# A change to a kernel

A Trainium2 kernel in raw Bass. Each change is traced through the code before it is run; then its result is given, and at the end why.

## The inputs

From the reference program:

~~~python
D_MODEL = 1024
BATCH = 1
SEQ = 512
DEPTH = 2
N_MIXERS = 2
ROPE_THETA = 10000.0
EPS = 1e-6
Q_BLOCK = 128
NEG_INF = -1e30
MAX_POS_OFFSET = 1024
DA_HEAD_DIM = 64
DA_HEADS = D_MODEL // (2 * DA_HEAD_DIM)
MLA_HEADS = 16
MLA_NOPE = 64
MLA_ROPE = 32
MLA_V = 64
MLA_Q_RANK = 384
MLA_KV_RANK = 256
N_GROUPS = 4
EXPERTS_PER_GROUP = 8
TOP_K = 2
EXPERT_FF = 256
kernel_name = "hybrid_diffattn_mla_hmoe_adaln"
~~~

The reference program's inputs, by name, type and shape:

~~~text
x: float32 [1, 512, 1024]
c: float32 [1, 1024]
positions: int32 [1, 512]
ada_w: float32 [2, 1024, 6144]
ada_b: float32 [2, 6144]
norm_mix: float32 [2, 1024]
norm_ffn: float32 [2, 1024]
da_w_qkv: float32 [1, 1024, 3072]
da_q_norm: float32 [1, 64]
da_k_norm: float32 [1, 64]
da_lambda_q1: float32 [1, 64]
da_lambda_k1: float32 [1, 64]
da_lambda_q2: float32 [1, 64]
da_lambda_k2: float32 [1, 64]
da_subln: float32 [1, 128]
da_w_o: float32 [1, 1024, 1024]
mla_w_in: float32 [1, 1024, 672]
mla_q_a_norm: float32 [1, 384]
mla_kv_a_norm: float32 [1, 256]
mla_w_uq: float32 [1, 384, 1536]
mla_w_ukv: float32 [1, 256, 2048]
mla_q_nope_norm: float32 [1, 64]
mla_q_pe_norm: float32 [1, 32]
mla_k_nope_norm: float32 [1, 64]
mla_k_pe_norm: float32 [1, 32]
mla_w_o: float32 [1, 1024, 1024]
moe_w_group: float32 [2, 1024, 4]
moe_b_group: float32 [2, 4]
moe_w_router: float32 [2, 1024, 32]
moe_b_router: float32 [2, 4, 8]
moe_w1: float32 [2, 4, 8, 1024, 256]
moe_w3: float32 [2, 4, 8, 1024, 256]
moe_w2: float32 [2, 4, 8, 256, 1024]
~~~

## The kernel

This version passes the check below. Parts that the changes do not touch are left out, as marked.

~~~python
import math
from contextlib import ExitStack
import concourse.bass as bass
from concourse import mybir
F32 = mybir.dt.float32
I32 = mybir.dt.int32
ALU = mybir.AluOpType
ACT = mybir.ActivationFunctionType
AX = mybir.AxisListType
P = 128
D = 1024
S = 512
T = S // P
C = D // P
# ... lines 15 to 19 left out
NOPE, ROPE, VD = 64, 32, 64
QK = NOPE + ROPE
MLA_H = 16
QR, KVR = 384, 256
QRC, KVC = QR // P, KVR // P
# ... lines 25 to 32 stand in the diff
NR = G + E
UNIT = 2048
# ... lines 35 to 40 stand in the diff
PI_B = 0.0019350051879882812
PI_C = TWO_PI - PI_A - PI_B
class Chain:
    def __init__(self, eng, sem):
        self.eng, self.sem, self.n = eng, sem, 0
    def link(self, instruction):
        self.n += 1
        instruction.then_inc(self.sem, 1)
        self.eng.wait_ge(self.sem, self.n)
def wait(eng, sem, value):
    if isinstance(value, int) and value <= 0:
        return
    eng.wait_ge(sem, value)
def ada_after(n):
    before = AHEAD + sum(2 if m % 3 < 2 else 1 for m in range(n))
# ... lines 56 to 82 left out
def build(nc, A, inv_da, inv_mla, out):
    stack = ExitStack()
    with stack:
        enter = stack.enter_context
        def sb(name, shape, dt=F32):
            return enter(nc.sbuf_tensor(name, shape, dt))
        sems = {}
        def sem(name):
            if name not in sems:
                sems[name] = enter(nc.semaphore("s_" + name))
            return sems[name]
        mod_d = nc.dram_tensor("mod_d", [2, 6 * D], F32)
        xn_d = [nc.dram_tensor(f"xn_d{l}", [S, D], F32) for l in range(2)]
        y_d = [nc.dram_tensor(f"y_d{l}", [2 * S, D], F32) for l in range(2)]
        tab_d = [nc.dram_tensor(f"tab_d{l}", [NSLOT, 1], I32) for l in range(2)]
        ring = sb("ring", [P, RING, UNIT])
        X = sb("X", [P, T, D])
        RA = sb("RA", [P, 4096])
        RH = sb("RH", [P, 4096])
        RV = sb("RV", [P, 4096])
        RQK = sb("RQK", [P, RING * UNIT])
        SCR = sb("SCR", [P, 4096])
        PS = sb("PS", [P, 3072])
        GM = sb("GM", [P, D])
        GF = sb("GF", [P, D])
        MR = sb("MR", [P, NH])
        ident = sb("ident", [P, P])
# ... lines 110 to 112 left out
        WGR = sb("WGR", [P, C, NR])
        RT = sb("RT", [P, T, 4, ROPE])
        small = sb("small", [P, 1088])
        idx = sb("idx", [P, 2, NPAIR], I32)
# ... lines 117 to 123 stand in the diff
            n = math.prod(shape)
            v = small[:, bump[0]:bump[0] + n]
            bump[0] += n
            assert bump[0] <= 1088
            if len(shape) == 2:
                return v.rearrange("p (a b) -> p a b", a=shape[0])
            if len(shape) == 3:
                return v.rearrange("p (a b c) -> p a b c", a=shape[0], b=shape[1])
            return v
        MODC = sm(2, 4, C)
        NRM = sm(2, 2, C)
        GC = sm(4, C)
        cc = sm(C)
# ... lines 137 to 146 left out
        lam = sm(4)
        subc = sm(1)
        qnc, knc = sm(1), sm(1)
        qan, kvan = sm(QRC), sm(KVC)
# ... lines 151 to 160 stand in the diff
            v = region[:, at:at + math.prod(shape)]
            if len(shape) == 2:
                return v.rearrange("p (a b) -> p a b", a=shape[0])
            if len(shape) == 3:
                return v.rearrange("p (a b c) -> p a b c", a=shape[0], b=shape[1])
            if len(shape) == 4:
                return v.rearrange("p (a b c d) -> p a b c d", a=shape[0], b=shape[1], c=shape[2])
            return v
# ... lines 169 to 171 left out
        OT = view(RA, 0, C, S)
# ... lines 173 to 186 left out
        xgT = [view(RV, 2048 + 1024 * b, C, P) for b in range(2)]
        ysb = [view(PS, 1024 * b, D) for b in range(2)]
        sil = view(PS, 2048, FF)
        hid = view(PS, 2048 + FF, 2, P)
        hidT = view(PS, 2048 + 2 * FF, 2, P)
        YP = [view(RH, 0, 2, D), view(RH, 2048, 2, D), view(RA, 0, 2, D), view(RA, 2048, 2, D)]
        bank = [ring, RQK[:, :].rearrange("p (s n) -> p s n", s=RING)]
        PB = [enter(nc.psum_tensor(f"PB{n}", [P, NH], F32)) for n in range(8)]
# ... lines 195 to 212 left out
        w1 = [A["moe_w1"][l].rearrange("g e (p c) f -> (g e) p (c f)", c=C) for l in range(2)]
        w3 = [A["moe_w3"][l].rearrange("g e (p c) f -> (g e) p (c f)", c=C) for l in range(2)]
        w2 = [A["moe_w2"][l].rearrange("g e (p c) d -> (g e) p (c d)", c=FF // P) for l in range(2)]
        def slots(l):
            return [(first_slot[l] + k) % RING for k in range(6)]
        block = enter(nc.Block())
        @block.sync
        def _(sp):
            def stream(l):
                for src, k, slot, held in plan[l]:
                    if held:
                        sp.wait_ge(sem(held[0]), held[1])
                    cols = src.shape[-1]
                    dst = ring[:, slot, 0:k * cols].rearrange("p (k n) -> p k n", k=k)
                    sp.dma_start(dst, src).then_inc(s_w[slot], 16)
            def experts(l, b, free, e0, e1, arrive):
                for k, (w, e) in enumerate(((w1, e0), (w1, e1), (w3, e0), (w3, e1), (w2, e0), (w2, e1))):
                    free(k)
                    src = w[l][bass.ds(e, 1)].rearrange("a p n -> p (a n)")
                    sp.dma_start(bank[b][:, slots(l)[k], :], src).then_inc(arrive(k), 16)
            def main(l, i, b):
                def free(k):
                    if isinstance(i, int) and i == 0:
                        if b == 0:
                            name, value = moe_holder[l][slots(l)[k]]
                            sp.wait_ge(sem(name), value)
                        if b == 1:
                            sp.wait_ge(sem("sc"), 32 * (l + 1))
                    else:
                        sp.wait_ge(sem(f"{'aby'[k // 2]}{l}"), 2 * i + b - 1)
                experts(l, b, free, 4 * i + 2 * b, 4 * i + 2 * b + 1,
                        lambda k: s_w[RING * b + slots(l)[k]])
            for l in range(2):
# ... lines 246 to 248 left out
                with sp.Fori(1, PAIRS // 2) as i:
                    for b in range(2):
# ... lines 251 to 262 stand in the diff
            sp.wait_ge(sem("out"), 16 * T)
        @block.tensor
        def _(pe):
            mm = nc.tensor.matmul
# ... lines 267 to 269 left out
                return ring[:, slot, :]
            def ada(u):
# ... lines 272 to 282 stand in the diff
                for t in range(T):
                    pe.wait_ge(sem("xn"), 4 * k + t + 1)
                    for c in range(C):
                        last = nc.tensor.transpose(PB[c][:, t * P:(t + 1) * P], XN[:, t, c * P:(c + 1) * P], ident[:, :])
# ... lines 287 to 364 left out
                        pe.wait_ge(sem("on"), t + 1)
# ... lines 366 to 384 left out
            def route(l):
# ... lines 386 to 394 left out
                M = view(SCR, 256, T, E)
                for t in range(T):
                    for k in range(t + 1):
                        mm(PB[1][:, t * E:(t + 1) * E], (tri if k == t else ones)[:, :], M[:, k, :], start=k == 0, stop=k == t)
# ... lines 399 to 405 stand in the diff
                for c in range(C):
                    last = nc.tensor.transpose(PB[c % 2][:, (c // 2) * P:(c // 2 + 1) * P], xg[b][:, c * P:(c + 1) * P], ident[:, :])
                last.then_inc(sem(f"xt{l}"), 1)
                arrived(0)
                pe.wait_ge(sem(f"xA{l}"), n + 1)
                pe.wait_ge(sem(f"xD{l}"), n + 1)
                for m, (o, done, read) in enumerate(((PB[2], "a", "sil"), (PB[3], "b", "hid"))):
                    if m:
# ... lines 414 to 422 stand in the diff
                for c in range(2):
                    last = nc.tensor.transpose(PB[4][:, c * P:(c + 1) * P], hid[:, c, :], ident[:, :])
# ... lines 425 to 437 stand in the diff
                    def arrived(m):
# ... lines 439 to 445 stand in the diff
                    for b in range(2):
# ... lines 447 to 456 stand in the diff
                def turn(t):
                    pe.wait_ge(sem("ln"), t + 1)
# ... lines 459 to 511 left out
                    attention(1, 8 * hb, 8 * hb + 8)
            pe.wait_ge(sem("const"), 3)
# ... lines 514 to 525 stand in the diff
            attention(0, 0, 32)
            project_out(0)
# ... lines 528 to 540 left out
        def _(act):
            fn = nc.scalar.activation
            chain = Chain(act, sem("act"))
# ... lines 544 to 550 stand in the diff
                (gnb[:, 0:DH], bc(A["da_q_norm"][0])),
                (gnb[:, DH:2 * DH], bc(A["da_k_norm"][0])),
                (gnb[:, 2 * DH:2 * DH + ROPE], bc(A["mla_q_pe_norm"][0])),
                (gnb[:, 2 * DH + ROPE:], bc(A["mla_k_pe_norm"][0])),
# ... lines 555 to 559 left out
                (qnc[0:NOPE, :], A["mla_q_nope_norm"][0].rearrange("(p c) -> p c", c=1)),
                (knc[0:NOPE, :], A["mla_k_nope_norm"][0].rearrange("(p c) -> p c", c=1)),
                (qan, A["mla_q_a_norm"][0].rearrange("(k p) -> p k", p=P)),
                (kvan, A["mla_kv_a_norm"][0].rearrange("(k p) -> p k", p=P)),
# ... lines 564 to 577 stand in the diff
            fn(view(RH, 2048, T, 48), view(RH, 0, T, 48), ACT.Sin)
            fn(view(RH, 2560, T, 48), view(RH, 0, T, 48), ACT.Sin, scale=0.5).then_inc(sem("sin"), 1)
            def norm(k):
                for t in range(T):
                    if k == 0:
                        act.wait_ge(sem("x"), 16 * T)
                    elif k == 2:
                        act.wait_ge(sem("comb"), t + 1)
# ... lines 586 to 590 left out
                    fn(view(PS, 0, D), X[:, t, :], ACT.Square, accum_out=ss[:, t:t + 1]).then_inc(sem("sq"), 1)
                    act.wait_ge(sem("sq"), 4 * k + t + 1)
                    fn(sd[:, t:t + 1], ss[:, t:t + 1], ACT.Sqrt, bias=eps, scale=1.0 / D).then_inc(sem("sd"), 1)
# ... lines 594 to 600 left out
            def root(out_, in_, scale, s):
                fn(out_, in_, ACT.Sqrt, bias=eps, scale=scale).then_inc(sem(s), 1)
            def da_project():
                def turned(m):
# ... lines 605 to 607 left out
                    src = PB[4][:, :].rearrange("p (h q) -> p h q", h=4)
                    if w == 0:
                        fn(daq[:, 4 * hb:4 * hb + 4, t * P:(t + 1) * P], src, ACT.Identity).then_inc(sem("datev"), 1)
# ... lines 611 to 615 left out
                for hb in range(2):
                    for w in range(3):
                        for t in range(T):
# ... lines 619 to 621 left out
                            if w == 2:
                                act.wait_ge(sem("daev"), n)
                                fn(V[:, t, hb * NH:(hb + 1) * NH], PB[n % 4][:, :], ACT.Identity).then_inc(sem("daev"), 1)
                            else:
                                wait(act, sem("dss"), m)
                                fn(SQ, PB[n % 4][:, :], ACT.Square).then_inc(sem("dsq"), 1)
# ... lines 628 to 632 left out
            def attention(l, i0, i1):
# ... lines 634 to 644 left out
                def turned(i):
# ... lines 646 to 649 left out
                    fn(aT[b][:, 0, 0:L], PB[4][:, 0:L], ACT.Identity).then_inc(sem("tev"), 1)
                def output(i):
                    (g, t), b, n = divmod(i, T), i % 2, 32 * l + i
                    act.wait_ge(sem("av"), n + 1)
                    fn(OTOK[:, t, g * P:(g + 1) * P], PB[6 + b][:, 0:P], ACT.Identity).then_inc(sem("oe"), 1)
# ... lines 655 to 673 left out
            def output_turn(l):
                for t in range(T):
                    m = 8 * l + 2 * t
                    for half in range(2):
                        act.wait_ge(sem("ott"), m + half + 1)
                        dst = OT[:, 4 * half:4 * half + 4, t * P:(t + 1) * P]
                        src = PB[4 + half][:, :].rearrange("p (k q) -> p k q", k=4)
                        if l == 0:
                            fn(dst, src, ACT.Identity, scale=subc).then_inc(sem("otev"), 1)
                        else:
                            fn(dst, src, ACT.Identity).then_inc(sem("otev"), 1)
            def latents():
                for t in range(T):
# ... lines 687 to 695 left out
                    fn(sd[:, 6:7], ss[:, 6:7], ACT.Sqrt, bias=eps, scale=1.0 / ROPE).then_inc(sem("lsd"), 1)
# ... lines 697 to 704 left out
            def mla():
                def turned(n):
# ... lines 707 to 709 left out
                    fn(mq[hb % 2][0:QK, :, t * P:(t + 1) * P], PB[4][0:QK, :].rearrange("p (h q) -> p h q", h=4),
                       ACT.Identity, scale=qnc[0:QK, :]).then_inc(sem("mtev"), 1)
                for hb in range(4):
                    for t in range(T):
# ... lines 714 to 721 left out
                        fn(sk, kv[:, :, 0:NOPE], ACT.Square).then_inc(sem("msq"), 1)
# ... lines 723 to 725 left out
                        fn(hsd[:, 0, 8:12], hss[:, 0, 8:12], ACT.Sqrt, bias=eps, scale=1.0 / ROPE).then_inc(sem("msd"), 1)
                        act.wait_ge(sem("my"), n + 1)
                        fn(V[:, t, hb * 256:(hb + 1) * 256].rearrange("p (h x) -> p h x", h=4), kv[:, :, NOPE:],
                           ACT.Identity).then_inc(sem("mvev"), 1)
# ... lines 730 to 733 left out
            def gate(l):
                act.wait_ge(sem("gl"), l + 1)
                v = view(SCR, 0, T, G)
                fn(v, v, ACT.Exp).then_inc(sem("gle"), 1)
                act.wait_ge(sem("el"), l + 1)
                v = view(SCR, 512, T, EPG)
                fn(v, v, ACT.Exp).then_inc(sem("ele"), 1)
            def expert_step(l, b, n, before):
                act.wait_ge(sem(f"xt{l}"), n + 1)
                wait(act, sem(f"b{l}"), before)
                for c in range(0, C, 2):
                    last = fn(xgT[b][:, c, :], PB[0][:, (c // 2) * P:(c // 2 + 1) * P], ACT.Identity,
                              bias=MODC[:, l, 2, c:c + 1], scale=GC[:, 2 * l + 1, c:c + 1])
                last.then_inc(sem(f"xA{l}"), 1)
                act.wait_ge(sem(f"a{l}"), n + 1)
                wait(act, sem(f"hid{l}"), n)
                fn(sil, PB[2][:, 0:FF], ACT.Silu).then_inc(sem(f"sil{l}"), 1)
# ... lines 751 to 774 stand in the diff
            attention(0, 0, 32)
            output_norm()
# ... lines 777 to 791 left out
        def _(dve):
# ... lines 793 to 795 left out
            tt, ts, stt, red = v.tensor_tensor, v.tensor_scalar, v.scalar_tensor_tensor, v.tensor_reduce
            def over(ap, axis, n):
                ap = ap.unsqueeze(axis)
                shape = list(ap.shape)
                shape[axis] = n
# ... lines 801 to 809 stand in the diff
            ang, kk, half = view(RH, 0, T, 48), view(RH, 512, T, 48), view(RH, 1024, T, 48)
            link(v.tensor_copy(posf, posi[:, :]))
            link(tt(ang, over(posf, 2, 48), over(invs, 1, T), ALU.mult))
            link(ts(kk, ang, 1.0 / TWO_PI, None, ALU.mult))
# ... lines 814 to 817 left out
            ts(ang, ang, math.pi * (1 - 1e-7), -math.pi * (1 - 1e-7), ALU.min, ALU.max).then_inc(sem("ang"), 1)
# ... lines 819 to 826 left out
            for tab, half_dim, at, g0 in ((DT, DH // 2, 0, 0), (RT, ROPE // 2, DH // 2, 2 * DH)):
                n = half_dim
                for w in range(2):
# ... lines 830 to 836 left out
                    link(ts(tab[:, :, 2 * w + 1, 0:n], tab[:, :, 2 * w + 1, 0:n], -1.0, None, ALU.mult))
            def ada_out(a):
# ... lines 839 to 847 stand in the diff
                    dve.wait_ge(sem("sd"), 4 * k + t + 1)
                    if t == 0 and k in (1, 3):
                        dve.wait_ge(sem("wo"), 2 * T * (k // 2 + 1))
                    if t == 0 and k == 2:
                        dve.wait_ge(sem("comb"), T)
# ... lines 853 to 862 left out
            def da_project():
                def step(hb, n12, n):
# ... lines 865 to 871 left out
                    red(hss[:, b, 0:8], SQ.rearrange("p (h x) -> p h x", h=8), AX.X, ALU.add).then_inc(sem("dss"), 1)
# ... lines 873 to 877 left out
                    src = PB[n % 4][:, :].rearrange("p (h x) -> p h x", h=8)
# ... lines 879 to 884 left out
                    tt(m2[:, :, nn:], src[:, :, 0:nn], over(sin[:, nn:], 1, 8), ALU.mult).then_inc(sem("daev"), 1)
# ... lines 886 to 888 left out
                       ALU.mult).then_inc(sem("day"), 1)
# ... lines 890 to 897 stand in the diff
                    t, b, n = i % T, i % 2, 32 * l + i
# ... lines 899 to 905 left out
                    ts(nmx[:, b], mx[:, b], -scale, None, ALU.mult).then_inc(sem("nm"), 1)
# ... lines 907 to 944 left out
            def output_norm():
                for t in range(T):
                    o = slice(8 * t, 8 * t + 8)
                    dve.wait_ge(sem("osq"), t + 1)
                    red(hss[:, 0, o], view(PS, 0, DA_H, P), AX.X, ALU.add).then_inc(sem("oss"), 1)
# ... lines 950 to 952 left out
                    tt(ot, ot, over(hrs[:, 0, o], 2, P), ALU.mult).then_inc(sem("on"), 1)
            def residual(l):
                dve.wait_ge(sem(f"gm{l}"), 16)
                for t in range(T):
                    for n in range(2):
# ... lines 958 to 960 left out
                        cols = slice(n * NH, (n + 1) * NH)
                        tt(tmp, PB[2 * t + n][:, :], GM[:, cols], ALU.mult).then_inc(sem("oev"), 1)
# ... lines 963 to 977 left out
            def gate(l):
                R = {}
                at = [0]
                def r(*shape):
                    x = view(SCR, at[0], *shape)
                    at[0] += math.prod(shape)
                    assert at[0] <= 4096
                    return x
# ... lines 986 to 991 left out
                s1 = r(T)
                LG = r(T, NR)
                sel = r(T * EPG, G)
                OH = r(T, 2, E)
# ... lines 996 to 1003 stand in the diff
                dve.wait_ge(sem("bgr"), 32 * (l + 1))
                dve.wait_ge(sem("lt"), 2 * (l + 1))
                link(v.tensor_copy(LG, PB[0][:, 0:T * NR].rearrange("p (t n) -> p t n", t=T)))
                link(red(m4, LG[:, :, 0:G], AX.X, ALU.max))
# ... lines 1008 to 1040 left out
                link(tt(s1, Wt[:, :, 0], Wt[:, :, 1], ALU.add))
                link(v.reciprocal(s1, s1))
                link(tt(s1, s1, gate_, ALU.mult))
                link(tt(Wt, Wt, over(s1, 2, 2), ALU.mult))
# ... lines 1045 to 1055 stand in the diff
                link(tt(slot, rank, ge, ALU.add))
                link(ts(base, i32f, float(CAP), None, ALU.mult))
                link(tt(slot, slot, over(base, 1, T), ALU.add))
                link(tt(tmp, OH, over(slot, 2, 2), ALU.mult))
# ... lines 1060 to 1075 stand in the diff
            def expert_step(l, b, q, n, before):
                dve.wait_ge(sem(f"xt{l}"), n + 1)
                wait(dve, sem(f"b{l}"), before)
                for c in range(1, C, 2):
                    last = ts(xgT[b][:, c, :], PB[1][:, (c // 2) * P:(c // 2 + 1) * P], GC[:, 2 * l + 1, c:c + 1],
                              MODC[:, l, 2, c:c + 1], ALU.mult, ALU.add)
                last.then_inc(sem(f"xD{l}"), 1)
                dve.wait_ge(sem(f"b{l}"), n + 1)
                dve.wait_ge(sem(f"sil{l}"), n + 1)
                wait(dve, sem(f"ht{l}"), n)
                tt(hid, sil.rearrange("p (m c) -> p c m", c=2), PB[3][:, 0:FF].rearrange("p (m c) -> p c m", c=2),
# ... lines 1087 to 1094 stand in the diff
                    for b in range(2):
# ... lines 1096 to 1113 stand in the diff
                    dve.wait_ge(sem("lsd"), t + 1)
                    v.reciprocal(rs[:, 4:7], sd[:, 4:7]).then_inc(sem("lrs"), 1)
# ... lines 1116 to 1118 left out
                    ts(LT_[:, QR:], o[1][:, 0:KVR], rs[:, 5:6], None, ALU.mult).then_inc(sem("ln"), 1)
                    src = o[1][:, KVR:KVR + ROPE].unsqueeze(1)
# ... lines 1121 to 1124 left out
            def rotate2(dst, src, cos, sin, t):
# ... lines 1126 to 1129 left out
                tt(m2[:, :, n:], src[:, :, 0:n], over(sin[:, n:], 1, 1), ALU.mult).then_inc(sem("lev"), 1)
# ... lines 1131 to 1138 left out
            def mla():
# ... lines 1140 to 1145 left out
                for hb in range(4):
                    for t in range(T):
# ... lines 1148 to 1155 left out
                        red(hss[:, 0, 4:8], sk, AX.X, ALU.add).then_inc(sem("mss"), 1)
# ... lines 1157 to 1175 left out
                            turned(n - 1)
# ... lines 1177 to 1182 stand in the diff
            da_project()
            gains(1)
# ... lines 1185 to 1202 left out
            experts(1)
            combine(1)
# ... lines 1205 to 1214 stand in the diff
            g.affine_select(out=ident[:, :], in_=ident[:, :], compare_op=ALU.not_equal, fill=1.0, base=0,
                            pattern=[[-1, P]], channel_multiplier=1).then_inc(sem("const"), 1)
            g.affine_select(out=tri[:, :], in_=tri[:, :], compare_op=ALU.is_gt, fill=0.0, base=0,
                            pattern=[[1, P]], channel_multiplier=-1).then_inc(sem("const"), 1)
            g.affine_select(out=mneg[:, :], in_=mneg[:, :], compare_op=ALU.is_ge, fill=NEG, base=0,
                            pattern=[[-1, P]], channel_multiplier=1).then_inc(sem("const"), 1)
# ... lines 1221 to 1285 stand in the diff
            def layer(l):
                for t in range(T):
# ... lines 1288 to 1295 left out
                g.affine_select(out=lt, in_=lt, compare_op=ALU.is_gt, fill=0.0, base=0,
                                pattern=[[1, E], [-1, E]], channel_multiplier=0).then_inc(sem("lt"), 1)
# ... lines 1298 to 1306 left out
                with nc.allow_non_contiguous_dma(reason="the slot table"):
                    pool.dma_start(idx[:, 0, :], tab_d[l][:, :].rearrange("(n p) o -> p (n o)", p=P)).then_inc(sem("tabl"), 16)
                pool.wait_ge(sem("xg0"), l + 1)
                def gather(b, q, n, before):
                    wait(pool, sem(f"xt{l}"), before)
                    wait(pool, sem(f"gath{l}{b}"), 16 * q)
                    pool.wait_ge(sem("idx"), l + 1)
                    g.tensor_copy(ci[:, b:b + 1], idx[:, 1, bass.ds(n, 1)]).then_inc(sem(f"gi{l}"), 1)
                    pool.wait_ge(sem(f"gi{l}"), n + 1)
                    settle()
                    pool.wait_ge(sem("xd"), 16 * T * (l + 1))
                    pool.indirect_dma_start(xg[b], None, xn_d[l][:, :],
                                            bass.IndirectOffsetOnAxis(ap=ci[:, b:b + 1], axis=0), bounds_check=last_token,
                                            oob_is_err=False).then_inc(sem(f"gath{l}{b}"), 16)
                def scatter(b, q, n):
                    wait(pool, sem(f"scat{l}{b}"), 16 * q)
# ... lines 1323 to 1329 stand in the diff
                                            ysb[b], None, bounds_check=last_pair, oob_is_err=False).then_inc(sem(f"scat{l}{b}"), 16)
                def turn(i):
# ... lines 1332 to 1334 left out
                half = PAIRS // 2
# ... lines 1336 to 1338 left out
                with pool.Fori(1, half - 1) as i:
                    turn(i)
                for b in range(2):
# ... lines 1342 to 1354 stand in the diff
                if l == 0:
                    router_weights(1)
                    pool.wait_ge(sem("comb"), T)
# ... lines 1358 to 1364 stand in the diff
        "mla_k_nope_norm", "mla_k_pe_norm", "mla_w_o", "moe_w_group", "moe_b_group", "moe_w_router",
        "moe_b_router", "moe_w1", "moe_w3", "moe_w2"]
def kernel(**inputs):
# ... lines 1368 to 1371 left out
    arrays, A = {}, {}
    for name in _INS:
        a = np.ascontiguousarray(inputs[name])
        arrays["in_" + name] = a
        A[name] = nc.dram_tensor("in_" + name, a.shape, mybir.dt.from_np(a.dtype), kind="ExternalInput").ap()
# ... lines 1377 to 1385 left out
~~~

## The check

Each version is built for the chip and then run in the instruction-level simulator with its race detector on. The run must end, and the outputs must be finite and agree with the reference within bounds. A version can fail by a data race, a semaphore race, a deadlock, NaN or inf, wrong values, a read of memory that it has not written, or a refusal by the build. The simulator fills memory that was never written with NaN and refuses most reads of bytes that still belong to an earlier tile.

## Change 1, to the kernel above

~~~diff
--- before.py
+++ after.py
@@ -25,8 +25,9 @@
 G, EPG, E, FF = 4, 8, 32, 256
 CAP = 64
 PAIRS = E // 2
-OVER = 2 * S // CAP - 1
-TAILS = (OVER + 1) // 2
+OVER = 2 * CAP
+LEVELS = -(-(S - CAP) // OVER)
+TAILS = 2 * S // CAP
 NPAIR = PAIRS + TAILS
 NSLOT = NPAIR * P
 NOWHERE = 1 << 20
@@ -35,6 +36,7 @@
 AHEAD = 8
 RING = 6
 NH = 512
+MOD_VECTORS = ((0, 1), (1,), (0,))
 MAGIC = 1.5 * 2.0 ** 23
 TWO_PI = 2 * math.pi
 PI_A = 6.28125
@@ -117,7 +119,7 @@
         ci = sb("ci", [P, 4], I32)
         pid = sb("pid", [P, T, 2], I32)
         sloti = sb("sloti", [P, T, 2], I32)
-        CTL = sb("CTL", [1, 1 + 2 * TAILS], I32)
+        CTL = sb("CTL", [1, 1 + TAILS], I32)
         posi = sb("posi", [P, T], I32)
         bump = [0]
         def sm(*shape):
@@ -151,10 +153,10 @@
         posf = sm(T)
         invs = sm(DH // 2 + ROPE // 2)
         Wt = sm(T, 2)
-        th = sm(7)
+        th = sm(LEVELS)
         i8 = sm(EPG)
         i32f = sm(E)
-        i16f = sm(2 * TAILS)
+        i16f = sm(TAILS)
         bgr = sm(NR)
         gnb = RV[:, 1024:1024 + 2 * DH + 2 * ROPE]
         def view(region, at, *shape):
@@ -251,12 +253,14 @@
                         main(l, i, b)
                 sp.wait_ge(sem("ctl"), l + 1)
                 tails = sp.value_load(CTL[0:1, 0:1], min_val=0, max_val=TAILS)
-                with sp.Fori(0, TAILS) as j:
-                    with sp.If(j < tails):
-                        e0 = sp.value_load(CTL[0:1, bass.ds(2 * j + 1, 1)], min_val=0, max_val=E - 1)
-                        e1 = sp.value_load(CTL[0:1, bass.ds(2 * j + 2, 1)], min_val=0, max_val=E - 1)
-                        experts(l, 1, lambda k: sp.wait_ge(sem(f"y{l}"), PAIRS + j) if k == 0 else None,
-                                e0, e1, lambda k: sem(f"wt{l}"))
+                with sp.Fori(0, TAILS // 2) as i:
+                    for b in range(2):
+                        with sp.If(2 * i + b < tails):
+                            e = sp.value_load(CTL[0:1, bass.ds(2 * i + b + 1, 1)], min_val=0, max_val=E - 1)
+                            for m, (w, done) in enumerate(((w1, "a"), (w3, "b"), (w2, "y"))):
+                                sp.wait_ge(sem(f"{done}{l}"), PAIRS + 2 * i + b - 1)
+                                sp.dma_start(bank[b][:, slots(l)[2 * m], :],
+                                             w[l][bass.ds(e, 1)].rearrange("a p n -> p (a n)")).then_inc(sem(f"wt{l}{b}"), 16)
             for t in range(T):
                 sp.wait_ge(sem("comb"), T + t + 1)
                 sp.dma_start(out[t * P:(t + 1) * P, :], X[:, t, :]).then_inc(sem("out"), 16)
@@ -272,11 +276,22 @@
                 w = take(0, "ada", u)
                 a, c = divmod(u, C)
                 if c == 0:
+                    if a > 1:
+                        columns(a - 1)
                     wait(pe, sem("mr"), a - 1)
                 for j in range(4):
                     last = mm(PB[5 + a % 2][32 * j:32 * j + 32, :], condr[:, c, :], w[:, j * NH:(j + 1) * NH],
                               start=c == 0, stop=c == C - 1)
                 last.then_inc(sem("ada"), 1)
+            def columns(a):
+                pe.wait_ge(sem("mr"), a + 1)
+                wait(pe, sem("mc"), a)
+                for v in MOD_VECTORS[a % 3]:
+                    for c in range(C):
+                        for j in range(2):
+                            last = mm(PB[7][64 * j:64 * j + 64, v * C + c:v * C + c + 1], MR[:, c:NH:C],
+                                      ident[:, 64 * v + 32 * j:64 * v + 32 * j + 1], start=True, stop=True)
+                last.then_inc(sem("mcp"), 1)
             def transpose_x(k):
                 if k in (1, 3):
                     pe.wait_ge(sem("oev"), 8 * (k // 2 + 1))
@@ -399,7 +414,7 @@
                 for k in range(T):
                     last = mm(PB[1][:, T * E:(T + 1) * E], ones[:, :], M[:, k, :], start=k == 0, stop=k == T - 1)
                 last.then_inc(sem("rank"), 1)
-            def expert_step(l, b, q, n, wb, arrived):
+            def expert_step(l, b, q, n, arrived, tiles):
                 pe.wait_ge(sem(f"gath{l}{b}"), 16 * (q + 1))
                 wait(pe, sem(f"xA{l}"), n)
                 wait(pe, sem(f"xD{l}"), n)
@@ -414,9 +429,9 @@
                         arrived(1)
                     wait(pe, sem(f"{read}{l}"), n)
                     for c in range(C):
-                        for e in range(2):
-                            last = mm(o[CAP * e:CAP * (e + 1), 0:FF], xgT[b][:, c, CAP * e:CAP * (e + 1)],
-                                      bank[wb][:, slots(l)[2 * m + e], c * FF:(c + 1) * FF], start=c == 0, stop=c == C - 1)
+                        for s0, s1, e in tiles:
+                            last = mm(o[s0:s1, 0:FF], xgT[b][:, c, s0:s1],
+                                      bank[b][:, slots(l)[2 * m + e], c * FF:(c + 1) * FF], start=c == 0, stop=c == C - 1)
                     last.then_inc(sem(f"{done}{l}"), 1)
                 pe.wait_ge(sem(f"hid{l}"), n + 1)
                 wait(pe, sem(f"hT{l}"), n)
@@ -425,13 +440,12 @@
                 last.then_inc(sem(f"ht{l}"), 1)
                 arrived(2)
                 pe.wait_ge(sem(f"hT{l}"), n + 1)
-                wait(pe, sem(f"yA{l}"), n)
                 wait(pe, sem(f"yD{l}"), n)
                 for m in range(2):
                     for c in range(2):
-                        for e in range(2):
-                            last = mm(PB[5 + m][CAP * e:CAP * (e + 1), :], hidT[:, c, CAP * e:CAP * (e + 1)],
-                                      bank[wb][:, slots(l)[4 + e], c * D + m * NH:c * D + (m + 1) * NH], start=c == 0, stop=c == 1)
+                        for s0, s1, e in tiles:
+                            last = mm(PB[5 + m][s0:s1, :], hidT[:, c, s0:s1],
+                                      bank[b][:, slots(l)[4 + e], c * D + m * NH:c * D + (m + 1) * NH], start=c == 0, stop=c == 1)
                 last.then_inc(sem(f"y{l}"), 1)
             def experts(l):
                 def step(i, b):
@@ -439,7 +453,7 @@
                         for e in range(2):
                             s = RING * b + slots(l)[2 * m + e]
                             pe.wait_ge(s_w[s], 16 * (moe_fills[l][s] + 1) + 16 * i)
-                    expert_step(l, b, i, 2 * i + b, b, arrived)
+                    expert_step(l, b, i, 2 * i + b, arrived, ((0, CAP, 0), (CAP, 2 * CAP, 1)))
                 for b in range(2):
                     step(0, b)
                 with pe.Fori(1, PAIRS // 2) as i:
@@ -447,10 +461,11 @@
                         step(i, b)
                 pe.wait_ge(sem("ctl"), l + 1)
                 tails = pe.value_load(CTL[0:1, 0:1], min_val=0, max_val=TAILS)
-                with pe.Fori(0, TAILS) as j:
-                    with pe.If(j < tails):
-                        pe.wait_ge(sem(f"wt{l}"), 96 * j + 96)
-                        expert_step(l, 0, PAIRS // 2 + j, PAIRS + j, 1, lambda m: None)
+                with pe.Fori(0, TAILS // 2) as i:
+                    for b in range(2):
+                        with pe.If(2 * i + b < tails):
+                            pe.wait_ge(sem(f"wt{l}{b}"), 48 * i + 48)
+                            expert_step(l, b, PAIRS // 2 + i, PAIRS + 2 * i + b, lambda m: None, ((0, OVER, 0),))
             def latents():
                 us = [take(1, "in", u) for u in range(3)]
                 W = QR + KVR + ROPE
@@ -514,12 +529,14 @@
             pe.wait_ge(sem("cond"), 1)
             for u in range(AHEAD):
                 ada(u)
-            pe.wait_ge(sem("mr"), 1)
+            columns(0)
+            pe.wait_ge(sem("mc"), 1)
             transpose_x(0)
             pe.wait_ge(sem("hA"), 4)
             pe.wait_ge(sem("hD"), 4)
             da_project()
-            pe.wait_ge(sem("mr"), 6)
+            columns(5)
+            pe.wait_ge(sem("mc"), 6)
             pe.wait_ge(sem("datev"), 16)
             pe.wait_ge(sem("daev"), 24)
             pe.wait_ge(sem("pool"), 5)
@@ -544,7 +561,6 @@
             def bc(v, n=P):
                 return v.partition_broadcast(n)
             loads = [
-                (cc, A["c"][0].rearrange("(p c) -> p c", c=C)),
                 (posi[:, :], A["positions"][0].rearrange("(t p) -> p t", p=P)),
                 (NRM[:, 0], A["norm_mix"].rearrange("l (p c) -> p l c", c=C)),
                 (NRM[:, 1], A["norm_ffn"].rearrange("l (p c) -> p l c", c=C)),
@@ -564,14 +580,16 @@
                 (invs[:, 0:DH // 2], bc(inv_da)),
                 (invs[:, DH // 2:], bc(inv_mla)),
             ]
+            with nc.allow_non_contiguous_dma(reason="short vectors"):
+                act.dma_start(cc, A["c"][0].rearrange("(p c) -> p c", c=C)).then_inc(sem("c"), 16)
+            for t in range(T):
+                act.dma_start(X[:, t, :], A["x"][0, t * P:(t + 1) * P, :]).then_inc(sem("x"), 16)
+            act.wait_ge(sem("c"), 16)
+            fn(cc, cc, ACT.Silu).then_inc(sem("silc"), 1)
             for dst, src in loads:
                 with nc.allow_non_contiguous_dma(reason="short vectors"):
                     act.dma_start(dst, src).then_inc(sem("in"), 16)
             assert len(loads) == N_IN
-            for t in range(T):
-                act.dma_start(X[:, t, :], A["x"][0, t * P:(t + 1) * P, :]).then_inc(sem("x"), 16)
-            act.wait_ge(sem("in"), 16 * N_IN)
-            fn(cc, cc, ACT.Silu).then_inc(sem("silc"), 1)
             act.wait_ge(sem("lams"), 1)
             fn(lam[:, 0:2], lam[:, 0:2], ACT.Exp).then_inc(sem("lame"), 1)
             act.wait_ge(sem("ang"), 1)
@@ -751,24 +769,18 @@
                 act.wait_ge(sem(f"ht{l}"), n + 1)
                 wait(act, sem(f"y{l}"), n)
                 fn(hidT, PB[4][:, 0:2 * P].rearrange("p (a q) -> p a q", a=2), ACT.Identity).then_inc(sem(f"hT{l}"), 1)
-                act.wait_ge(sem(f"y{l}"), n + 1)
-            def expert_out(l, b, q):
-                wait(act, sem(f"scat{l}{b}"), 16 * q)
-                fn(ysb[b][:, 0:NH], PB[5][:, :], ACT.Identity).then_inc(sem(f"yA{l}"), 1)
             def experts(l):
                 for b in range(2):
                     expert_step(l, b, b, b - 1)
-                    expert_out(l, b, 0)
                 with act.Fori(1, PAIRS // 2) as i:
                     for b in range(2):
                         expert_step(l, b, 2 * i + b, 2 * i + b - 1)
-                        expert_out(l, b, i)
                 act.wait_ge(sem("ctl"), l + 1)
                 tails = act.value_load(CTL[0:1, 0:1], min_val=0, max_val=TAILS)
-                with act.Fori(0, TAILS) as j:
-                    with act.If(j < tails):
-                        expert_step(l, 0, PAIRS + j, PAIRS + j)
-                        expert_out(l, 0, PAIRS // 2 + j)
+                with act.Fori(0, TAILS // 2) as i:
+                    for b in range(2):
+                        with act.If(2 * i + b < tails):
+                            expert_step(l, b, PAIRS + 2 * i + b, PAIRS + 2 * i + b - 1)
             norm(0)
             modulate(0)
             da_project()
@@ -801,9 +813,9 @@
                 return ap.broadcast_to(shape)
             v.memset(eps, EPS).then_inc(sem("dve"), 1)
             chain.n += 1
-            dve.wait_ge(sem("in"), 16 * N_IN)
             dve.wait_ge(sem("silc"), 1)
             v.tensor_copy(condr, over(cc, 2, 32)).then_inc(sem("cond"), 1)
+            dve.wait_ge(sem("in"), 16 * N_IN)
             lp = view(RV, 0, 2, DH)
             link(tt(lp, lamv[:, 0:4:2], lamv[:, 1:4:2], ALU.mult))
             red(lam[:, 0:2], lp, AX.X, ALU.add).then_inc(sem("lams"), 1)
@@ -839,9 +851,15 @@
                 dve.wait_ge(sem("ada"), 8 * a + 8)
                 dve.wait_ge(sem("ab"), 64 * (a + 1))
                 tt(MR[:, :], MR[:, :], PB[5 + a % 2][:, :], ALU.add).then_inc(sem("mr"), 1)
+            def columns_out(a):
+                l, gr = divmod(a, 3)
+                dve.wait_ge(sem("mcp"), a + 1)
+                for v_ in MOD_VECTORS[gr]:
+                    last = v.tensor_copy(MODC[:, l, gr + v_ if gr < 2 else 3], PB[7][:, v_ * C:(v_ + 1) * C])
+                last.then_inc(sem("mc"), 1)
             def gains(k):
                 l, w = divmod(k, 2)
-                dve.wait_ge(sem("mc"), 16 * (4 * l + 2 * w + 2))
+                dve.wait_ge(sem("mc"), 3 * l + 2 * w + 1)
                 stt(GC[:, k], MODC[:, l, 2 * w + 1], 1.0, NRM[:, w, l], ALU.add, ALU.mult).then_inc(sem("gc"), 1)
             def norm(k):
                 for t in range(T):
@@ -890,8 +908,11 @@
                 for n in range(24):
                     step(*divmod(n, 12), n)
                     for u in ada_after(n):
+                        if u % C == 0 and u > AHEAD:
+                            columns_out(u // C - 1)
                         if u % C == C - 1:
                             ada_out(u // C)
+                columns_out(5)
             def attention(l, i0, i1):
                 scale = DH ** -0.5 if l == 0 else QK ** -0.5
                 def maxima(i):
@@ -996,8 +1017,8 @@
                 tmp = r(T, 2, E)
                 rank, slot, slotf = r(T, E), r(T, E), r(T, 2)
                 cnt, extra, cum, base, ge = r(E), r(E), r(E), r(E), r(T, E)
-                cmp7 = r(E, 7)
-                tailf = r(1 + 2 * TAILS)
+                cmp = r(E, LEVELS)
+                tailf = r(1 + TAILS)
                 at[0] = 2816
                 lt = r(E, E)
                 dve.wait_ge(sem("lg"), l + 1)
@@ -1045,11 +1066,11 @@
                 dve.wait_ge(sem("rank"), l + 1)
                 link(v.tensor_copy(rank, PB[1][:, 0:T * E].rearrange("p (t e) -> p t e", t=T)))
                 link(v.tensor_copy(cnt, PB[1][:, T * E:(T + 1) * E]))
-                link(tt(cmp7, over(cnt, 2, 7), over(th, 1, E), ALU.is_gt))
-                link(red(extra, cmp7, AX.X, ALU.add))
+                link(tt(cmp, over(cnt, 2, LEVELS), over(th, 1, E), ALU.is_gt))
+                link(red(extra, cmp, AX.X, ALU.add))
                 link(tt(lt, lt, over(extra, 1, E), ALU.mult))
                 link(red(cum, lt, AX.X, ALU.add))
-                link(ts(base, cum, float(CAP), float(E * CAP - CAP), ALU.mult, ALU.add))
+                link(ts(base, cum, float(OVER), float(E * CAP - CAP), ALU.mult, ALU.add))
                 link(stt(base, i32f, -float(CAP), base, ALU.mult, ALU.add))
                 link(ts(ge, rank, float(CAP), None, ALU.is_ge))
                 link(tt(ge, ge, over(base, 1, T), ALU.mult))
@@ -1060,16 +1081,14 @@
                 link(red(slotf, tmp, AX.X, ALU.add))
                 v.tensor_copy(sloti[:, :, :], slotf).then_inc(sem("slot"), 1)
                 link(tt(extra, extra, cum, ALU.add))
-                o16 = view(SCR, 2816, 2 * TAILS, E)
-                o16b = view(SCR, 2816 + 2 * TAILS * E, 2 * TAILS, E)
-                link(tt(o16, over(i16f, 2, E), over(cum, 1, 2 * TAILS), ALU.is_ge))
-                link(tt(o16b, over(i16f, 2, E), over(extra, 1, 2 * TAILS), ALU.is_lt))
+                o16 = view(SCR, 2816, TAILS, E)
+                o16b = view(SCR, 2816 + TAILS * E, TAILS, E)
+                link(tt(o16, over(i16f, 2, E), over(cum, 1, TAILS), ALU.is_ge))
+                link(tt(o16b, over(i16f, 2, E), over(extra, 1, TAILS), ALU.is_lt))
                 link(tt(o16, o16, o16b, ALU.mult))
-                link(tt(o16, o16, over(i32f, 1, 2 * TAILS), ALU.mult))
+                link(tt(o16, o16, over(i32f, 1, TAILS), ALU.mult))
                 link(red(tailf[:, 1:], o16, AX.X, ALU.add))
-                link(ts(cmp7[:, 0, 0:1], extra[:, E - 1:E], 1.0, None, ALU.mult))
-                link(tt(o16[:, 0, 0:TAILS], i16f[:, 0:2 * TAILS:2], cmp7[:, 0, 0:1].broadcast_to([P, TAILS]), ALU.is_lt))
-                link(red(tailf[:, 0:1], o16[:, 0, 0:TAILS], AX.X, ALU.add))
+                link(v.tensor_copy(tailf[:, 0:1], extra[:, E - 1:E]))
                 v.tensor_copy(CTL[:, :], tailf[0:1, :]).then_inc(sem("ctl"), 1)
                 dve.wait_ge(sem("tabl"), 16 * (l + 1))
                 ts(idx[:, 1, :], idx[:, 0, :], 1, None, ALU.logical_shift_right).then_inc(sem("idx"), 1)
@@ -1087,8 +1106,12 @@
                    ALU.mult).then_inc(sem(f"hid{l}"), 1)
                 dve.wait_ge(sem(f"y{l}"), n + 1)
                 wait(dve, sem(f"scat{l}{b}"), 16 * q)
-                v.tensor_copy(ysb[b][:, NH:], PB[6][:, :]).then_inc(sem(f"yD{l}"), 1)
+                for m in range(2):
+                    cols = slice(m * NH, (m + 1) * NH)
+                    last = tt(ysb[b][:, cols], PB[5 + m][:, :], GF[:, cols], ALU.mult)
+                last.then_inc(sem(f"yD{l}"), 1)
             def experts(l):
+                dve.wait_ge(sem(f"gf{l}"), 16)
                 for b in range(2):
                     expert_step(l, b, 0, b, b - 1)
                 with dve.Fori(1, PAIRS // 2) as i:
@@ -1096,18 +1119,16 @@
                         expert_step(l, b, i, 2 * i + b, 2 * i + b - 1)
                 dve.wait_ge(sem("ctl"), l + 1)
                 tails = dve.value_load(CTL[0:1, 0:1], min_val=0, max_val=TAILS)
-                with dve.Fori(0, TAILS) as j:
-                    with dve.If(j < tails):
-                        expert_step(l, 0, PAIRS // 2 + j, PAIRS + j, PAIRS + j)
+                with dve.Fori(0, TAILS // 2) as i:
+                    for b in range(2):
+                        with dve.If(2 * i + b < tails):
+                            expert_step(l, b, PAIRS // 2 + i, PAIRS + 2 * i + b, PAIRS + 2 * i + b - 1)
             def combine(l):
-                dve.wait_ge(sem(f"gf{l}"), 16)
                 for t in range(T):
                     dve.wait_ge(sem(f"yl{t}"), 16 * (l + 1))
                     y = YP[t]
-                    link(ts(y[:, 0], y[:, 0], Wt[:, t, 0:1], None, ALU.mult))
-                    link(stt(y[:, 0], y[:, 1], Wt[:, t, 1:2], y[:, 0], ALU.mult, ALU.add))
-                    link(tt(y[:, 0], y[:, 0], GF[:, :], ALU.mult))
-                    tt(X[:, t, :], X[:, t, :], y[:, 0], ALU.add).then_inc(sem("comb"), 1)
+                    link(stt(X[:, t, :], y[:, 0], Wt[:, t, 0:1], X[:, t, :], ALU.mult, ALU.add))
+                    stt(X[:, t, :], y[:, 1], Wt[:, t, 1:2], X[:, t, :], ALU.mult, ALU.add).then_inc(sem("comb"), 1)
             def latents():
                 for t in range(T):
                     o = [PB[2 * (t % 2)], PB[2 * (t % 2) + 1]]
@@ -1177,6 +1198,7 @@
                     turned(hb * T + T - 1)
                     attention(1, 8 * hb, 8 * hb + 8)
             ada_out(0)
+            columns_out(0)
             gains(0)
             norm(0)
             modulate(0)
@@ -1205,10 +1227,16 @@
         @block.gpsimd
         def _(pool):
             g = nc.gpsimd
+            def bias_rows(a):
+                l, gr = divmod(a, 3)
+                for j in range(4):
+                    n = (4 * gr + j) * NH
+                    pool.dma_start(MR[32 * j:32 * j + 32, :], A["ada_b"][l, n:n + NH].partition_broadcast(32)).then_inc(sem("ab"), 16)
+            bias_rows(0)
             g.memset(ones[:, :], 1.0)
             g.memset(ident[:, :], 0.0)
             g.memset(mneg[:, :], 0.0)
-            tabinit = view(RQK, 0, NSLOT // P).bitcast(I32)
+            tabinit = idx[:, 0, :]
             g.memset(tabinit, NOWHERE)
             g.memset(tri[:, :], 1.0).then_inc(sem("pool"), 1)
             pool.wait_ge(sem("pool"), 1)
@@ -1221,65 +1249,43 @@
             g.iota(pid[:, :, :], [[2 * P, T], [1, 2]], base=0, channel_multiplier=2)
             g.iota(i8, [[1, EPG]], base=0, channel_multiplier=0, allow_small_or_imprecise_dtypes=True)
             g.iota(i32f, [[1, E]], base=0, channel_multiplier=0, allow_small_or_imprecise_dtypes=True)
-            g.iota(i16f, [[1, 2 * TAILS]], base=0, channel_multiplier=0, allow_small_or_imprecise_dtypes=True)
-            g.iota(th, [[CAP, 7]], base=CAP, channel_multiplier=0, allow_small_or_imprecise_dtypes=True).then_inc(sem("pool"), 1)
+            g.iota(i16f, [[1, TAILS]], base=0, channel_multiplier=0, allow_small_or_imprecise_dtypes=True)
+            g.iota(th, [[OVER, LEVELS]], base=CAP, channel_multiplier=0, allow_small_or_imprecise_dtypes=True).then_inc(sem("pool"), 1)
             pool.wait_ge(sem("pool"), 2)
             g.memset(qnc[NOPE:QK, :], 1.0)
             g.memset(knc[NOPE:QK, :], 1.0).then_inc(sem("pool"), 1)
-            for l in range(2):
-                pool.dma_start(tab_d[l][:, :].rearrange("(p n) o -> p (n o)", p=P), tabinit).then_inc(sem("tabi"), 16)
             def router_weights(l):
                 with nc.allow_non_contiguous_dma(reason="narrow router weights"):
                     pool.dma_start(WGR[:, :, 0:G], A["moe_w_group"][l].rearrange("(p c) n -> p c n", c=C)).then_inc(sem("wgr"), 16)
                     pool.dma_start(WGR[:, :, G:], A["moe_w_router"][l].rearrange("(p c) n -> p c n", c=C)).then_inc(sem("wgr"), 16)
                     pool.dma_start(bgr[:, 0:G], A["moe_b_group"][l].partition_broadcast(P)).then_inc(sem("bgr"), 16)
                     pool.dma_start(bgr[:, G:], A["moe_b_router"][l].rearrange("g e -> (g e)").partition_broadcast(P)).then_inc(sem("bgr"), 16)
-            def bias_rows(a):
-                l, gr = divmod(a, 3)
-                wait(pool, sem("mo"), 16 * a)
-                for j in range(4):
-                    n = (4 * gr + j) * NH
-                    pool.dma_start(MR[32 * j:32 * j + 32, :], A["ada_b"][l, n:n + NH].partition_broadcast(32)).then_inc(sem("ab"), 16)
-            columns = [0]
-            def column(dst, l, w):
-                src = mod_d[l, w * D:(w + 1) * D].rearrange("(p c) -> p c", c=C)
-                with nc.allow_non_contiguous_dma(reason="a vector by partition"):
-                    pool.dma_start(dst, src).then_inc(sem("mc"), 16)
-                columns[0] += 1
-                pool.wait_ge(sem("mc"), 16 * columns[0])
             def gate_row(l, w):
                 dst, s = (GM, f"gm{l}") if w == 2 else (GF, f"gf{l}")
                 pool.dma_start(dst[:, :], mod_d[l, w * D:(w + 1) * D].partition_broadcast(P)).then_inc(sem(s), 16)
             def mod_group(a):
                 l, gr = divmod(a, 3)
                 pool.wait_ge(sem("mr"), a + 1)
-                pool.dma_start(mod_d[l, gr * 2 * D:(gr + 1) * 2 * D].rearrange("(j n) -> j n", j=4),
-                               MR[0:P:32, :]).then_inc(sem("mo"), 16)
-                pool.wait_ge(sem("mo"), 16 * (a + 1))
+                if gr:
+                    pool.dma_start(mod_d[l, gr * 2 * D:(gr + 1) * 2 * D].rearrange("(j n) -> j n", j=4),
+                                   MR[0:P:32, :]).then_inc(sem("mo"), 16)
+                    pool.wait_ge(sem("mo"), 16 * (2 * l + gr))
+                pool.wait_ge(sem("mcp"), a + 1)
                 if a < 5:
                     bias_rows(a + 1)
-                if gr == 0:
-                    column(MODC[:, l, 0], l, 0)
-                    column(MODC[:, l, 1], l, 1)
-                elif gr == 1:
-                    column(MODC[:, l, 2], l, 3)
-                    if l == 0:
-                        gate_row(0, 2)
-                else:
-                    column(MODC[:, l, 3], l, 4)
-                    if l == 0:
-                        gate_row(0, 5)
+                if l == 0 and gr:
+                    gate_row(0, 3 * gr - 1)
             last_token, last_pair = pool.to_reg(S - 1), pool.to_reg(2 * S - 1)
-            bias_rows(0)
-            router_weights(0)
-            mod_group(0)
+            for l in range(2):
+                pool.dma_start(tab_d[l][:, :].rearrange("(p n) o -> p (n o)", p=P), tabinit).then_inc(sem("tabi"), 16)
             pool.wait_ge(sem("tabi"), 32)
             pool.wait_ge(sem("pool"), 3)
             g.memset(dak[0][64:P, :, :], 0.0).then_inc(sem("pool"), 1)
             pool.wait_ge(sem("pool"), 4)
             g.memset(dak[1][0:64, :, :], 0.0).then_inc(sem("pool"), 1)
             pool.wait_ge(sem("pool"), 5)
-            for a in range(1, 6):
+            router_weights(0)
+            for a in range(6):
                 mod_group(a)
             def settle():
                 pool.sem_inc(sem("pool_turns"), 1)
@@ -1323,7 +1329,6 @@
                     pool.wait_ge(sem("idx"), l + 1)
                     g.tensor_copy(ci[:, 2 + b:3 + b], idx[:, 0, bass.ds(n, 1)]).then_inc(sem(f"si{l}"), 1)
                     pool.wait_ge(sem(f"si{l}"), n + 1)
-                    pool.wait_ge(sem(f"yA{l}"), n + 1)
                     pool.wait_ge(sem(f"yD{l}"), n + 1)
                     settle()
                     pool.indirect_dma_start(y_d[l][:, :], bass.IndirectOffsetOnAxis(ap=ci[:, 2 + b:3 + b], axis=0),
@@ -1342,13 +1347,18 @@
                     scatter(b, half - 1, PAIRS - 2 + b)
                 pool.wait_ge(sem("ctl"), l + 1)
                 tails = pool.value_load(CTL[0:1, 0:1], min_val=0, max_val=TAILS)
-                with pool.Fori(0, TAILS) as j:
-                    with pool.If(j < tails):
-                        gather(0, half + j, PAIRS + j, PAIRS + j)
-                        scatter(0, half + j, PAIRS + j)
-                pool.wait_ge(sem(f"scat{l}1"), 16 * half)
-                pool.wait_ge(sem(f"scat{l}0"), tails * 16 + 16 * half)
-                settle()
+                with pool.Fori(0, TAILS // 2) as i:
+                    for b in range(2):
+                        with pool.If(2 * i + b < tails):
+                            gather(b, half + i, PAIRS + 2 * i + b, PAIRS + 2 * i + b - 1)
+                            scatter(b, half + i, PAIRS + 2 * i + b)
+                for b in range(2):
+                    pool.wait_ge(sem(f"scat{l}{b}"), 16 * half)
+                with pool.Fori(0, TAILS // 2) as i:
+                    for b in range(2):
+                        with pool.If(2 * i + b < tails):
+                            pool.wait_ge(sem(f"scat{l}{b}"), 16 * (half + i) + 16)
+                            settle()
                 for t in range(T):
                     pool.dma_start(YP[t], y_d[l][2 * t * P:2 * (t + 1) * P, :]
                                    .rearrange("(p k) n -> p k n", k=2)).then_inc(sem(f"yl{t}"), 16)
@@ -1358,7 +1368,7 @@
                     gate_row(1, 5)
             layer(0)
             layer(1)
-N_IN = 19
+N_IN = 18
 _INS = ["x", "c", "positions", "ada_w", "ada_b", "norm_mix", "norm_ffn", "da_w_qkv", "da_q_norm", "da_k_norm",
         "da_lambda_q1", "da_lambda_k1", "da_lambda_q2", "da_lambda_k2", "da_subln", "da_w_o", "mla_w_in",
         "mla_q_a_norm", "mla_kv_a_norm", "mla_w_uq", "mla_w_ukv", "mla_q_nope_norm", "mla_q_pe_norm",
~~~

### Trace

1. The diff, in order.
   - Constants: OVER=128, LEVELS=ceil(448/128)=4, TAILS=16, NPAIR=32, NSLOT=4096; MOD_VECTORS is new.
   - SBUF: CTL stays [1,17], th has 4 columns, i16f has 16.
   - SP: tail weights go one expert at a time into both banks, on wt{l}{b}.
   - PE: `columns` writes PB[7] from MR and ident (mr, mc, mcp). expert_step takes `tiles` and drops yA. Tails alternate b.
   - ACT: c loads first on its own semaphore, N_IN=18; expert_out is gone.
   - DVE: columns_out, gains counts, 4-level compare, base with OVER, CTL, GF applied in expert_step, shorter combine.
   - Pool: bias rows first, tabinit in idx, mod groups without the column DMAs, alternating tails, new final scat waits.

2. Does the table arithmetic hold? With rank >= 64, base = 128*cum + 2048 - 64 - 64*e, and 64*e is added back. So slot = rank - 64 + 2048 + 128*cum. Rank 64 at cum 0 gives 2048 = PAIRS*128, the first slot of pair 16. An expert with 512 tokens exceeds 64, 192, 320 and 448, so it takes 4 tails, which hold exactly 448 rows. An extra tail needs at least 65 pairs, so 1024 pairs give at most 15 tails, under 16. CTL is read up to index 2*7+1+1=16, its last element. The arithmetic closes.

3. Scratch: o16 and o16b are 16*32 each, 2816..3840, inside SCR. They overlay lt only after `red(cum, lt...)` is linked. cmp shrinks from 224 to 128 columns and tailf stays 17. `tailf[:, 0:1]` takes extra[E-1] after the linked `extra += cum`, which is the total tail count.

4. tabinit is idx[:,0,:], [P,32] int32, and NSLOT//P=32, so the shapes agree. The memset precedes the tri memset whose increment Pool awaits. The two DMAs read it and `tabi` 32 is awaited before layer(0) loads the table into idx. The write is therefore ordered after the reads.

5. Does `columns` give the right layout? lhsT `MR[:, c:NH:C]` is [128,64], and rhs is one ident column, 64v+32j. Output row m is MR[64v+32j, c+8m], element 512j+8m+c of vector v. "(p c)" with c=8 puts it at partition 64j+m, the written row. MODC indices are 0,1 for group 0, 2 for group 1 and 3 for group 2, as the removed column calls had. All 128 MR rows are finite: four 32-row bias DMAs and four 32-row ada outputs cover them.

6. PSUM bits: each column matmul is a complete group with start=True. The Trainium skill's PSUM page says that such a start clears bits, not data, so columns already written survive.

7. PB[7] has other users. transpose_x(0) writes PB[0..7] after `mc` 1, when DVE has read PB[7]. da_project begins after hA and hD 4, so modulation has read the transposes. attention(0) begins after `mc` 6. Between groups, `wait(pe, sem("mc"), a)` protects the DVE read. These accesses close.

8. Can PE and DVE block each other? ada_after gives 8,9; 10,11; 12; 13,14; 15,16. At n=4 DVE runs step(4), ada_out(1), then columns_out(1). PE finishes ada(15), then at u=16 awaits mr 2 and gives mcp 2. ada_out(1) needs ada 16 and ab 128. Pool issues bias_rows(1) after mr 1 and mcp 1, both already produced. In the middle, u=31 is at n=13 and u=32 at n=14, in the same order. At the end ada_out(5) precedes columns(5), then columns_out(5). No cycle shows; the exact place of ada in PE's loop is among the lines left out.

9. MR reuse: bias_rows(a+1) follows mr, mcp, and for gr 1 and 2 mo at 16, 32, 48, one DMA each. Group 0 makes no DMA and its vectors feed only MODC. Gains wait for mc 1, 3, 4, 6, matching the groups that fill their MODC entries.

10. ACT no longer awaits `in`. The list loses one entry, 19 to 18. cc has semaphore c, then silc to DVE. The lambda exp follows lams and Sin follows ang, both after DVE's `in` wait. Later norm vectors are ordered through the same DVE increments.

11. Main expert steps: PB[5] and PB[6] are both read by DVE, with GF as the SBUF operand, so one PSUM input each. PE awaits yD n before rewriting them. ACT dropped `y` n+1, but its hidT write still awaits y n. Scatter awaits yD n+1 and DVE awaits scat 16q. GF is ready by gf{l}; its layer 1 load follows comb T, after every layer 0 read.

12. Combine: X + w0*y0, linked, then + w1*y1. Since y is already times GF, this equals the old sum up to rounding. comb still rises once per t.

13. Tail steps: n=16, b=0, q=8; n=17, b=1, q=8; last possible n=31, b=1, q=15. gath is 16*(q+1), following eight main gathers per b. xgT[b] is rewritten after b >= n-1, so step n-2 has finished. SP awaits a, b, y >= n-1 for the same bank. wt reaches 48i+48 only with all three loads, and the next round's loads need step n's increments. PE reads slots 0, 2 and 4, those SP fills.

14. Does another load reach bank 0 during tails? Earlier tails used bank 1 only; now layer 0 tails write and read ring slots, while `stream(1)` also fills ring slots after waits taken from plan. The held values lie in left-out lines. If they are a fixed y0 or a0 count near PAIRS, a tail's ring read would be unordered with that prefetch; if they are comb, it closes. The printed lines do not decide it.

15. Final scat waits: each bank first reaches 128, then each executed tail reaches 16*(half+i)+16. With 3 tails, b=0 waits to 160 and b=1 to 144. With 0 tails the two static waits cover the YP reads directly.

16. The printed changes trace cleanly. The riskiest closed access is PB[7] between columns and transposes, held by the mc waits. The open exposure is the ring during layer 0 tails, which would be a data race if it exists. The forecast is a pass with that reservation.

Verdict before the run: it passes the check (chance of passing: 62 in 100).

### Result

The version passed the check.

## Why change 1 passed

A near version failed with a data race:

~~~text
RaceCondition: Single-core race (core 0)
WRITE(RQK) without proper synchronization with prior op READ(RQK) that updates s_tabi to 32, but this WRITE only waited on s_tabi >= 0. The prior op is SDMA packets on SWDGE queue 0 (qPoolDynamic) engines 0,1,2,3,4,5,6,7,8,9,10,11,12,13,14,15 (#5 on engine 0).
Prior Instruction I-8204 :  PL DMACopy out=[dt.int32@tab_d1_set:[[32, 128], [1, 32]]] in=[dt.int32@RQK_set:[[12288, 128], [1, 32]]] queue=qPoolDynamic mode=Copy oob_is_err=True cce_op=AluOpType.bypass single_packet=False ant_dge_precooked=False  update:S[s_tabi]+=16
[cut]
~~~

From that version to this one:

~~~diff
--- before.py
+++ after.py
@@ -1237,5 +1237,5 @@
             g.memset(ident[:, :], 0.0)
             g.memset(mneg[:, :], 0.0)
-            tabinit = view(RQK, 0, NSLOT // P).bitcast(I32)
+            tabinit = idx[:, 0, :]
             g.memset(tabinit, NOWHERE)
             g.memset(tri[:, :], 1.0).then_inc(sem("pool"), 1)
~~~

The change was most exposed at the slot-table initialiser. Both versions issue the two `tab_d` DMAs from Pool, and only Pool waits for `tabi` 32. With the table held in `view(RQK, 0, NSLOT // P)`, another engine's write to RQK can overtake those reads. The message says exactly this: a WRITE(RQK) that "only waited on s_tabi >= 0" against the DMA reading RQK into `tab_d1`. It does not name the writer; a `daq` or `dak` write of `da_project` is likely, but their views are not printed.

The kernel before the change also used RQK. What likely protected it was that later Pool DMAs were awaited: `ada_out(0)` needed `ab` 64 from `bias_rows(0)`, which was then issued after the `tab_d` DMAs, and `gains(0)` needed `mc` 32 from the removed `column` path, both before modulation and projection. The Trainium skill says that within one queue of one SDMA engine a later completion implies that earlier descriptors have finished reading. Change 1 issues `bias_rows(0)` ahead of the `tab_d` DMAs and makes `mc` a DVE increment, so that indirect order is gone.

The line `tabinit = idx[:, 0, :]` moves the source out of RQK. The next printed write to those bytes, the `tabl` load, is issued by Pool after `pool.wait_ge(sem("tabi"), 32)`. The deciding rule, that an overwrite must be ordered after the DMA's read, comes from the message; the closing wait comes from the code.

On a chip. No chip run of this version is shown, and a pass in the simulator leaves that open.

The trace in hindsight. The forecast was right. Step 4 decided it: it orders the `idx` reads before the table load, though no step asked what leaving RQK avoids.

Step 2 is false in "which hold exactly 448 rows": four tails hold 4*128 = 512 rows, of which 448 are needed. It is also false in "CTL is read up to index 2*7+1+1=16": with at most 15 tails the last read is index 15. Step 13's "n=31, b=1" is false: the last possible tail is n=30, b=0, q=15.

Step 14 and the end of step 8 rested on left-out lines. The pass shows no ring race or deadlock in the run made; the 15-tail case is not shown to have run.

To carry over. When a change removes awaited DMAs from a queue or moves them ahead of others, check whether their completion was also what ordered earlier DMA reads on that queue before another engine overwrote the source. A wait on the issuing engine alone does not hold back the others.
